# A change to a kernel

A Trainium2 kernel in Tile for eight cores. Each change is traced through the code before it is run; then its result is given, and at the end why.

## The inputs

From the reference program:

~~~python
D_MODEL = 1024
BATCH = 1
SEQ = 1024
DEPTH = 1
DSA_PATTERNS = ((128, 1), (512, 4), (2048, 16))
DSA_GROUPS = 3
DSA_HEADS = 8
DSA_HEAD_DIM = 64
DSA_WIDTH = DSA_HEADS * DSA_HEAD_DIM
DSA_BLOCK = 128
ROPE_THETA = 10000.0
GDN_HEADS = 8
GDN_KEY_DIM = 64
GDN_VAL_DIM = 64
GDN_K_WIDTH = GDN_HEADS * GDN_KEY_DIM
GDN_V_WIDTH = GDN_HEADS * GDN_VAL_DIM
GDN_CONV = 4
GDN_CHUNK = 64
NORM_EPS = 1e-6
IN_SIZES = (
    DSA_GROUPS * 3 * DSA_WIDTH,
    DSA_WIDTH,
    2 * GDN_K_WIDTH + GDN_V_WIDTH,
    GDN_V_WIDTH,
    GDN_HEADS,
    GDN_HEADS,
    D_MODEL,
    D_MODEL,
)
IN_WIDTH = sum(IN_SIZES)
kernel_name = 'hybrid_dilated_attn_gated_deltanet_block'
_drawn_inputs = setup_float32
def setup_float32(seed: int = 0) -> dict:
    key = jax.random.key(0)
    ks = jax.random.split(key, 12)
    f32 = jnp.float32
    x = jax.random.normal(ks[0], (BATCH, SEQ, D_MODEL), f32)
    norm_w = 1.0 + 0.05 * jax.random.normal(ks[1], (DEPTH, D_MODEL), f32)
    w_in = jax.random.normal(ks[2], (DEPTH, D_MODEL, IN_WIDTH), f32) * D_MODEL ** -0.5
    conv_w = jax.random.normal(ks[3], (DEPTH, GDN_CONV, 2 * GDN_K_WIDTH + GDN_V_WIDTH), f32) * GDN_CONV ** -0.5
    a_log = jnp.log(jax.random.uniform(ks[4], (DEPTH, GDN_HEADS), f32, 1.0, 16.0))
    dt_bias = 0.5 * jax.random.normal(ks[5], (DEPTH, GDN_HEADS), f32)
    gdn_norm_w = 1.0 + 0.05 * jax.random.normal(ks[6], (DEPTH, GDN_VAL_DIM), f32)
    w_up_a = jax.random.normal(ks[7], (DEPTH, DSA_WIDTH, D_MODEL), f32) * DSA_WIDTH ** -0.5
    w_up_b = jax.random.normal(ks[8], (DEPTH, GDN_V_WIDTH, D_MODEL), f32) * GDN_V_WIDTH ** -0.5
    w_out = jax.random.normal(ks[9], (DEPTH, D_MODEL, D_MODEL), f32) * D_MODEL ** -0.5
    final_norm_w = 1.0 + 0.05 * jax.random.normal(ks[10], (D_MODEL,), f32)
    return {'x': x, 'norm_w': norm_w, 'w_in': w_in, 'conv_w': conv_w, 'a_log': a_log,
            'dt_bias': dt_bias, 'gdn_norm_w': gdn_norm_w, 'w_up_a': w_up_a, 'w_up_b': w_up_b,
            'w_out': w_out, 'final_norm_w': final_norm_w}
def setup_float32(seed=0):
    import zlib
    import numpy as np
    out = dict(_drawn_inputs(seed))
    spreads = {}
    factors = {'gdn_norm_w': 3.654}
    for name, (base, spread) in spreads.items():
        noise = np.random.default_rng([zlib.crc32(name.encode()), seed]).standard_normal(out[name].shape)
        drawn = base * np.exp(spread * noise) if base else spread * noise
        out[name] = jnp.asarray(drawn.astype(out[name].dtype))
    for name, factor in factors.items():
        out[name] = (out[name] * factor).astype(out[name].dtype)
    return out
def setup_inputs():
    return {k: jnp.asarray(v).astype(jnp.bfloat16) for k, v in setup_float32(0).items()}
~~~

## The kernel

This version passes the check below. Parts that the changes do not touch are left out, as marked.

~~~python
import numpy as np
import ml_dtypes
import concourse.bass as bass
from concourse import mybir
from concourse.libnrt import PhysicalAddress, logical_to_physical_core_id
from concourse.replica_groups import get_dma_mask_from_physical
BF = mybir.dt.bfloat16
F32 = mybir.dt.float32
AF = mybir.ActivationFunctionType
ALU = mybir.AluOpType
GROUPS = [list(range(8))]
EPS = 1e-6
def input_shard_spec():
    return {}
def _consts():
    p = np.arange(128)[:, None]
    f = np.arange(128)[None, :]
    same = (p // 64) == (f // 64)
    ident = (p == f).astype(np.float32)
# ... lines 20 to 26 left out
    ml = (same & (p <= f)).astype(np.float32)
# ... lines 28 to 58 left out
def kernel(tc, ins, outs):
# ... lines 60 to 62 left out
    cb_d = nc.inline_tensor(cbn, "cbf")
    cs_d = nc.inline_tensor(csn, "ccs")
    cf_d = nc.inline_tensor(cfn, "cf32")
    sel_d = nc.inline_tensor(seln, "csel")
    id_d = nc.inline_tensor(idn, "cid")
    w_in = ins["w_in"]
    x_d = ins["x"]
    pid = nc.partition_id()
    from contextlib import ExitStack
    es = ExitStack()
    with es:
        cp = es.enter_context(tc.sbuf_pool(name="const", bufs=1))
        wk = es.enter_context(tc.sbuf_pool(name="work", bufs=1))
        pp = es.enter_context(tc.psum_pool(name="ps", bufs=1))
        def ps(tag, bufs, dt=F32, name=None):
            n = 512 if dt == F32 else 1024
            return pp.tile([128, n], dt, tag=tag, bufs=bufs, name=name or tag)
        CB = cp.tile([128, cbn.shape[1]], BF, name="CB")
        CF = cp.tile([128, cfn.shape[1]], F32, name="CF")
        CS = cp.tile([128, 2048], BF, name="CS")
        X = cp.tile([128, 1024], BF, name="X")
        ident = cp.tile([128, 128], BF, name="ident")
# ... lines 85 to 94 stand in the diff
            w = cp.tile([128, 8, 128], BF, name=f"W{i}")
            for j, off in enumerate((off1, off2)):
                nc.sync.dma_start(
                    out=w[:, :, j * 64:(j + 1) * 64],
                    in_=w_in[0, :, bass.ds(pid * 64 + off, 64)].rearrange("(k p) c -> p k c", p=128))
            WT.append(w)
        def dsa(g, t):
            return g * 1536 + t * 512
# ... lines 103 to 109 stand in the diff
                              in_=ins["conv_w"][0, :, bass.ds(pid * 64 + off, 64)].rearrange("j c -> c j"))
        adt = cp.tile([128, 2], BF, name="adt")
        nc.sync.dma_start(out=adt[:, 0:1], in_=ins["a_log"][0:1, bass.ds(pid, 1)].broadcast_to([128, 1]))
# ... lines 113 to 146 stand in the diff
        bf2 = CB[:, 10 * 128:]
        gsel = bf2[:, 0:32]
        gs = [bf2[:, 32 + r * 128:32 + (r + 1) * 128] for r in range(4)]
        lti, ltr = CF[:, 0:128], CF[:, 128:256]
# ... lines 151 to 156 stand in the diff
        hT = [cp.tile([128, 8, 512 + 128 * b], BF, name=f"hT{b}") for b in range(2)]
        F = [hT[b][:, :, 0:512] for b in range(2)]
        hTa = cp.tile([128, 2, 640], BF, name="hTa")
# ... lines 160 to 174 stand in the diff
            for kc in range(8):
                nc.tensor.transpose(pt[:, kc * 128:(kc + 1) * 128], xs[:, kc * 128:(kc + 1) * 128], ident[:])
            pv = pt[:].rearrange("p (k b t) -> p k b t", k=8, b=2)
            for b in range(2):
                nc.vector.tensor_tensor(hv[b], pv[:, :, b, :], nwt[:].unsqueeze(2).broadcast_to([128, 8, 64]), ALU.mult)
            pb = ps("mm", 2)
            for kc in range(8):
                nc.tensor.matmul(v3(pb[0:16, 0:128], 2), wba[:, kc, :], hTa[:, :, kc * 64:kc * 64 + 64], start=(kc == 0), stop=(kc == 7))
            nc.scalar.activation(hTo[1][0:16, 512:640], pb[0:16, 0:128], AF.Copy)
            nc.vector.tensor_tensor(hTo[1][32:48, 512:640], pb[0:16, 0:128], hTo[1][0:16, 512:640], ALU.subtract)
            with tc.collective(replica_groups=GROUPS, shared_outs=[hT[0][:], hT[1][:]], sems=2) as cc:
                for b in range(2):
                    inc = cc.remote_dma_broadcast_einops(hT[b][:], hTo[b], remote_sem=cc.sems[b], repeat="R p f -> S p R f")
                for b in range(2):
                    cc.wait_inc(cc.sems[b], inc, acquire=[hT[b][:]])
        def proj(i, b):
            p_ = ps("mm", 2)
            for kc in range(8):
                nc.tensor.matmul(v3(p_[:], 8), WT[i - 1][:, kc, :], hT[b][:, :, kc * 64:(kc + 1) * 64],
                                 start=(kc == 0), stop=(kc == 7))
            return p_
        def v3(ap, a):
            return ap.rearrange("p (a b) -> p a b", a=a)
# ... lines 198 to 206 left out
        qT = cp.tile([64, 1024], BF, name="qT")
        gnw = cp.tile([128, 1], F32, name="gnw")
        ba = cp.tile([128, 8, 2], F32, name="ba")
        pba = {}
        def gdn_consts():
            nc.vector.tensor_scalar(cwf[:, 0:4], cwt[:, 0:4], 0.5, None, ALU.mult)
            nc.vector.tensor_scalar(cwf[0:64, 4:8], cwt[0:64, 4:8], 0.5, None, ALU.mult)
            nc.vector.tensor_scalar(gnw[64:128, :], gnwt[64:128, :], 0.5, None, ALU.mult)
            for j in range(4):
                nc.vector.tensor_scalar(dcw[:, j, :], ident, cwf[:, j:j + 1], None, ALU.mult)
                nc.vector.tensor_scalar(dcw[0:64, 4 + j, 0:64], ident[0:64, 0:64], cwf[0:64, 4 + j:5 + j], None, ALU.mult)
        def gdn_proj(b):
            cs = b * 512
# ... lines 220 to 227 left out
            p_ = ps("mm", 2)
# ... lines 229 to 234 left out
        gg = cp.tile([128, 8], F32, name="gg")
        beta = cp.tile([128, 8], F32, name="beta")
        eG = cp.tile([128, 8], F32, name="eG")
        eGr = cp.tile([128, 8], F32, name="eGr")
        def gdn_gates():
# ... lines 240 to 251 left out
            nc.vector.tensor_tensor(y[:], y[:], y2[:], ALU.add)
            nc.vector.tensor_scalar(gg[:], y[:], nea[:], -1.0, ALU.mult, ALU.mult)
            nc.scalar.activation(beta[:], ba[:, :, 0], AF.Tanh, scale=0.5)
            nc.vector.tensor_scalar(beta[:], beta[:], 0.5, 0.5, ALU.mult, ALU.add)
            pg = ps("gd", 3)
            nc.tensor.matmul(pg[:, 0:8], lti, gg[:], start=True, stop=True)
            nc.tensor.matmul(pg[:, 8:16], ltr, gg[:], start=True, stop=True)
            nc.scalar.activation(eG[:], pg[:, 0:8], AF.Exp)
            nc.scalar.activation(eGr[:], pg[:, 8:16], AF.Exp)
        def bc(ap, n):
            return ap.unsqueeze(2).broadcast_to([ap.shape[0], ap.shape[1], n])
        og = cp.tile([128, 1024], BF, name="og")
        S = [None]
        def gdn_half(b):
            cs = b * 512
            pr = slice(4 * b, 4 * b + 4)
            for (dst, rows, raw, j0) in ((sil, 128, craw1, 0), (qT, 64, craw2, 4)):
                pc = ps("gd", 3)
                for j in range(4):
                    nc.tensor.matmul(pc[0:rows, :], dcw[0:rows, j0 + j, 0:rows], raw[:, cs + j:cs + j + 512],
                                     start=(j == 0), stop=(j == 3))
# ... lines 273 to 324 stand in the diff
            pqk = ps("gd", 3)
# ... lines 326 to 344 stand in the diff
            nc.vector.tensor_copy(Q[0][:].rearrange("p a b -> p (a b)"), pt[:, 0:512])
            def mm4(lhs, rhs):
                o = ps("gd", 3)
                for p in range(4):
                    nc.tensor.matmul(o[:, p * 128:(p + 1) * 128], lhs[:, p, :], rhs[:, p, :], start=True, stop=True)
                return o
# ... lines 351 to 378 stand in the diff
                rw = slice(par * 64, par * 64 + 64)
                om = ps("gd", 3)
                for p in range(4):
                    nc.tensor.matmul(om[0:64, p * 64:(p + 1) * 64], UW[rw, p, 0:64], kd[rw, p, :], start=True, stop=True)
                    nc.tensor.matmul(om[0:64, 256 + p * 64:256 + (p + 1) * 64], kd[rw, p, :], UW[rw, p, 64:128], start=True, stop=True)
                mtv = MT[:].rearrange("p (a t) c -> p a t c", t=2)[:, :, par, :]
                div = dI[:].rearrange("p (a t) c -> p a t c", t=2)[:, :, par, :]
                bnv = Bn[:].rearrange("p (a t) c -> p a t c", t=2)[:, :, par, :]
                nc.vector.tensor_tensor(mtv, div, v3(om[0:64, 0:256], 4), ALU.subtract)
                nc.scalar.activation(bnv, v3(om[0:64, 256:512], 4), AF.Copy)
# ... lines 389 to 395 stand in the diff
                Sl.append(S[0])
                sn = wk.tile([64, 64], BF, name="Sst", bufs=18)
                if S[0] is None:
                    nc.vector.tensor_copy(sn[:], Bn[:, n, :])
                else:
                    sp_ = ps("gd", 3)
                    nc.tensor.matmul(sp_[0:64, 0:64], MT[:, n, :], S[0][:], start=True, stop=True)
                    nc.vector.tensor_tensor(sn[:], sp_[0:64, 0:64], Bn[:, n, :], ALU.add)
                S[0] = sn
            oo = ps("gd", 3)
            for p in range(4):
                nc.tensor.matmul(oo[64:128, p * 128:(p + 1) * 128], UW[:, p, 64:128], at[:, p * 128:(p + 1) * 128],
                                 start=(p == 0), stop=False, skip_group_check=True)
            for n in range(8):
# ... lines 410 to 426 stand in the diff
                nc.tensor.matmul(prb[64:128, p * 128:(p + 1) * 128], rob[:, p:p + 1].broadcast_to([128, 64]), ident[:],
                                 start=True, stop=True)
            nc.vector.tensor_tensor(og[64:128, cs:cs + 512], ozs[64:128, :], prb[64:128, :], ALU.mult)
        cosT, sinT = CS[:, 0:1024], CS[:, 1024:2048]
# ... lines 431 to 437 left out
        V0 = cp.tile([128, 8, 64], BF, name="V0")
        V12 = cp.tile([128, 8, 128], BF, name="V12")
        def rope(i, b):
            cs = b * 512
            p_ = proj(i, b)
            raw = wk.tile([128, 512], BF, bufs=2, name="raw")
            nc.scalar.activation(raw[:], p_[:], AF.Copy)
# ... lines 445 to 451 stand in the diff
                nc.vector.tensor_tensor(q2[64:128, cs:cs + 512], pr_[0:64, :], tcs[0:64, :], ALU.add)
                nc.vector.tensor_tensor(k2t[64:128, cs:cs + 512], pr_[64:128, :], tcs[64:128, :], ALU.add)
            else:
                nc.vector.tensor_tensor((qA if i == 3 else kA)[:, cs:cs + 512], pr_[:], tcs[:], ALU.add)
        def m4(ap, b, r):
            return ap[:, b * 512 + r:(b + 1) * 512:4]
        def dsa_v(b):
            cs = b * 512
            p_ = proj(6, b)
            tz = wk.tile([64, 512], BF, name="tza")
            nc.scalar.activation(tz[:], p_[0:64, :], AF.Tanh, scale=0.5)
            nc.vector.scalar_tensor_tensor(zsa[:, cs:cs + 512], tz[:], 1.0, p_[0:64, :], ALU.add, ALU.mult)
            nc.scalar.activation(vdz[64:128, cs:cs + 512], p_[64:128, :], AF.Copy)
            pt = ps("sc", 2, BF)
            for t in range(4):
                nc.tensor.transpose(pt[:, t * 64:(t + 1) * 64], vdz[64:128, cs + t * 128:cs + (t + 1) * 128], ident[64:128, 64:128])
            nc.vector.tensor_copy(V0[:, 4 * b:4 * b + 4, :], v3(pt[:, 0:256], 4))
            p_ = proj(7, b)
            nc.scalar.activation(v12[:, cs:cs + 512].rearrange("p (r a) -> p r a", r=4), p_[:].rearrange("p (a r) -> p r a", r=4), AF.Copy)
            pt = ps("sc", 2, BF)
            for r in range(4):
                nc.tensor.transpose(pt[:, r * 128:(r + 1) * 128], v12[:, cs + r * 128:cs + (r + 1) * 128], ident[:])
            nc.vector.tensor_copy(V12[:, 4 * b:4 * b + 4, :], v3(pt[:, 0:512], 4))
        def dsa_half(b):
            cs = b * 512
            m0 = wk.tile([128, 2, 4], F32, bufs=2, name="m0")
# ... lines 478 to 484 stand in the diff
                    lo = 128 if n == 0 else 0
                    w = 256 - lo
                    k0 = max(n - 1, 0) * 128
                    nc.tensor.matmul(sc[:, 0:w], qA[0:64, n * 128:(n + 1) * 128], kA[0:64, k0:k0 + w], start=True, stop=True)
                    stat = m0
                else:
                    r = i - 4
                    lo, w = (128, 256) if b == 0 else (0, 512)
                    o = 0
                    if b == 1:
                        nc.tensor.matmul(sc[:, 0:128], m4(qA[64:128], b, r), m4(kA[64:128], 0, r), start=True, stop=True)
                        o = 128
                    nc.tensor.matmul(sc[:, o:o + 128], m4(qA[64:128], b, r), m4(kA[64:128], b, r), start=True, stop=True)
                    nc.tensor.matmul(sc[:, o + 128:o + 256], m4(q2[64:128], b, r), m4(k2t[64:128], b, r), start=True, stop=True)
                    if b == 1:
                        nc.tensor.matmul(sc[:, 384:512], m4(q2[64:128], b, r), m4(k2t[64:128], 0, r), start=True, stop=True)
                    stat = m1
                c = i % 4
# ... lines 503 to 511 stand in the diff
                nc.vector.tensor_copy(hl[:, :, 0, :], m_[:])
                nc.vector.tensor_tensor(hl[:, :, 1, :], m_[:], hl[:, :, 0, :], ALU.subtract)
                mh.append(hl)
            e1 = wk.tile([128, 4, 4, 4], BF, name="e1", bufs=2)
            e2 = wk.tile([128, 4, 4, 4], BF, name="e2", bufs=2)
            nc.vector.tensor_tensor(e1[:], mh[0][:].rearrange("p a b c -> p (a b) c").unsqueeze(2).broadcast_to([128, 4, 4, 4]),
                                    em1.unsqueeze(1).unsqueeze(3).broadcast_to([128, 4, 4, 4]), ALU.mult)
            nc.vector.tensor_tensor(e2[:], mh[1][:].rearrange("p a b c -> p (a b) c").unsqueeze(2).broadcast_to([128, 4, 4, 4]),
                                    em2.unsqueeze(1).unsqueeze(3).broadcast_to([128, 4, 4, 4]), ALU.mult)
            pw = ps("sc", 2)
# ... lines 522 to 525 left out
            po_ = wk.tile([128, 2, 2, 4], F32, name="po_", bufs=2)
            pwv = pw[:, 0:32].rearrange("p (f m h c) -> p m h f c", f=2, m=2, h=2)
            pws = wk.tile([128, 32], F32, name="pws", bufs=2)
            nc.vector.tensor_copy(pws[:], pw[:, 0:32])
            pwv = pws[:].rearrange("p (f m h c) -> p m h f c", f=2, m=2, h=2)
            for m_ in range(2):
                nc.vector.tensor_tensor(po_[:, m_, :, :], pwv[:, m_, 0], pwv[:, m_, 1], ALU.add)
            wt = wk.tile([128, 8], F32, bufs=2, name="wt")
            wtb = wk.tile([128, 8], BF, bufs=2, name="wtb")
            d = wk.tile([128, 8], F32, bufs=2, name="d")
            nc.vector.tensor_tensor(d[:, 0:4], po_[:, 0, 1], m0[:, 0], ALU.subtract)
            nc.vector.tensor_tensor(d[:, 4:8], po_[:, 0, 0], m1[:, 0], ALU.subtract)
            nc.scalar.activation(d[:], d[:], AF.Exp)
            nc.vector.tensor_tensor(d[:, 0:4], po_[:, 1, 1], d[:, 0:4], ALU.mult)
            nc.vector.tensor_tensor(d[:, 4:8], po_[:, 1, 0], d[:, 4:8], ALU.mult)
            nc.vector.tensor_tensor(d[:, 0:4], d[:, 0:4], m0[:, 1], ALU.add)
            nc.vector.tensor_tensor(d[:, 4:8], d[:, 4:8], m1[:, 1], ALU.add)
# ... lines 543 to 573 stand in the diff
                nc.tensor.matmul(pb[64:128, i:512:4], wtb[:, 4 + i:5 + i].broadcast_to([128, 64]), ident[:], start=True, stop=True)
            wb = wk.tile([128, 512], BF, name="wb")
            nc.scalar.activation(wb[:], pb[:], AF.Copy)
            tt = wk.tile([128, 512], BF, name="tt")
            nc.vector.tensor_tensor(tt[:], oT[:], wb[:], ALU.mult)
            t1 = wk.tile([64, 512], BF, name="t1")
            nc.vector.tensor_copy(t1[:], tt[64:128, :])
            nc.vector.tensor_tensor(t1[:], t1[:], tt[0:64, :], ALU.add)
            nc.vector.tensor_tensor(og[0:64, cs:cs + 512], t1[:], zsa[:, cs:cs + 512], ALU.mult)
# ... lines 583 to 590 stand in the diff
                        nc.tensor.matmul(v3(p_[:, c * 128:(c + 1) * 128], 2), wg[c4][:, kc, c * 128:(c + 1) * 128],
                                         hTa[:, :, kc * 64:kc * 64 + 64], start=(kc == 0), stop=(kc == 7))
                nc.scalar.activation(tg[:, c4 * 4:(c4 + 1) * 4, :].rearrange("p a b -> p (a b)"), p_[:], AF.Tanh, scale=0.5)
        EV = [cp.tile([128, 8, 64], BF, name=f"EV{b}") for b in range(2)]
        def exchange(b):
            with tc.collective(replica_groups=GROUPS, shared_outs=[EV[b][:]], sems=1) as cc:
                (r,) = cc.sems
                inc = cc.remote_dma_broadcast_einops(EV[b][:], v3(og[:, b * 512:(b + 1) * 512], 8), remote_sem=r,
                                                     rearrange="R P S F -> S P R F")
                cc.wait_inc(r, inc, acquire=[EV[b][:]])
        def tail(b):
            ev = EV[b]
            ya = ps("mm", 2)
            yb = ps("mm", 2)
# ... lines 605 to 626 stand in the diff
            nc.tensor.matmul(pf[:, 0:1], pairm, s1[:], start=True, stop=True)
# ... lines 628 to 634 stand in the diff
                for arm in tc.SwitchCoreId([mybir.EngineType.Pool]):
                    me = arm.logical % 8
                    base = arm.logical - me
                    ph = logical_to_physical_core_id(base, arm.node_id_4)
                    pa = PhysicalAddress.from_phys(ph)
                    cc.remote_dma(F[b][:, me, :], yo[:], remote_sem=r, pid=pa.pnc, routing_id=pa.rid,
# ... lines 641 to 643 left out
                                  for q in range(8))
                        cc.wait_inc(r, tot, acquire=[F[b]])
            for ch in range(2):
# ... lines 647 to 654 stand in the diff
        gdn_half(0)
        gdn_proj(1)
        gdn_half(1)
        for b in range(2):
# ... lines 659 to 666 stand in the diff
~~~

## The check

Each version is built for the chip and then run in the instruction-level simulator with its race detector on. The run must end, and the outputs must be finite and agree with the reference within bounds. A version can fail by a data race, a semaphore race, a deadlock, NaN or inf, wrong values, a read of memory that it has not written, or a refusal by the build. The simulator fills memory that was never written with NaN and refuses most reads of bytes that still belong to an earlier tile. Tile gives a tile its slot at its first write; tiles of one tag take their slots in the order in which the code first writes them, while other ready work may be reordered; a deadlock over slots is found when the kernel is built. The race detector takes semaphore waits and drains, with what follows from them, as order. Queue order serves between TensorE's matmuls and transposes, except in the row-tile case below; on another engine it does not order a compute instruction's write after an earlier compute instruction's read, whatever the distance. It also counts as data races, when nothing orders them, two engines on one PSUM bank and 32-partition quadrant, reads included; two matmuls from different row tiles of one tiling mode into one bank and quadrant; and two Pool instructions in which different Q7 cores both read or both write the same 16 partitions, the cores being counted from each operand's start partition. A wait on an engine's compute instruction covers its earlier compute instructions. Most reads of SBUF or PSUM bytes last written under another tensor's name are refused, padding included.

## Change 1, to the kernel above

~~~diff
--- before.py
+++ after.py
@@ -85,10 +85,10 @@
         selt = cp.tile([48, 2], BF, name="selt")
         nwt = cp.tile([128, 8], BF, name="nwt")
         wba = cp.tile([128, 8, 16], BF, name="wba")
+        nc.sync.dma_start(out=X[0:64, :], in_=x_d[0, bass.ds(pid * 64, 64), :])
+        nc.scalar.dma_start(out=X[64:128, :], in_=x_d[0, bass.ds(pid * 64 + 512, 64), :])
         nc.scalar.dma_start(out=ident[:], in_=id_d[:, :])
         nc.scalar.dma_start(out=nwt[:], in_=ins["norm_w"][0, :].rearrange("(k p) -> p k", p=128))
-        nc.sync.dma_start(out=X[0:64, :], in_=x_d[0, bass.ds(pid * 64, 64), :])
-        nc.scalar.dma_start(out=X[64:128, :], in_=x_d[0, bass.ds(pid * 64 + 512, 64), :])
         nc.sync.dma_start(out=wba[:], in_=w_in[0, :, 7168:7184].rearrange("(k p) c -> p k c", p=128))
         WT = []
         def load_w(i, off1, off2):
@@ -103,7 +103,6 @@
         load_w(1, 5632, 6144)
         load_w(2, 5120, 6656)
         nc.scalar.dma_start(out=selt[:], in_=sel_d[bass.ds(pid, 1), :, :].rearrange("o p c -> (o p) c"))
-        nc.scalar.dma_start(out=CB[:], in_=cb_d[:, :])
         cwt = cp.tile([128, 8], BF, name="cwt")
         for rows, c0, off in ((slice(0, 64), 0, 512), (slice(64, 128), 0, 1024), (slice(0, 64), 4, 0)):
             nc.sync.dma_start(out=cwt[rows, c0:c0 + 4],
@@ -113,34 +112,6 @@
         nc.sync.dma_start(out=adt[:, 1:2], in_=ins["dt_bias"][0:1, bass.ds(pid, 1)].broadcast_to([128, 1]))
         gnwt = cp.tile([128, 1], BF, name="gnwt")
         nc.sync.dma_start(out=gnwt[64:128, :], in_=ins["gdn_norm_w"][0, :].unsqueeze(1))
-        nc.sync.dma_start(out=CF[:], in_=cf_d[:, :])
-        load_w(3, dsa(0, 0), dsa(1, 0))
-        load_w(4, dsa(0, 1), dsa(1, 1))
-        nc.sync.dma_start(out=CS[:], in_=cs_d[:, :])
-        load_w(5, dsa(2, 0), dsa(2, 1))
-        load_w(6, 4608, dsa(0, 2))
-        load_w(7, dsa(1, 2), dsa(2, 2))
-        wg = {}
-        def load_wg(j):
-            wgj = wk.tile([128, 8, 512], BF, tag="wg", bufs=2, name="wg")
-            wg[j] = wgj
-            nc.sync.dma_start(out=wg[j][:], in_=w_in[0, :, 7184 + j * 512:7184 + (j + 1) * 512].rearrange("(k p) c -> p k c", p=128))
-        load_wg(0)
-        load_wg(1)
-        wup = cp.tile([128, 8, 1024], BF, name="wup")
-        nc.sync.dma_start(out=wup[0:64, :, :], in_=ins["w_up_a"][0].rearrange("(r p) c -> p r c", p=64))
-        nc.sync.dma_start(out=wup[64:128, :, :], in_=ins["w_up_b"][0].rearrange("(r p) c -> p r c", p=64))
-        wout = cp.tile([128, 8, 1024], BF, name="wout")
-        nc.sync.dma_start(out=wout[:], in_=ins["w_out"][0].rearrange("(k p) c -> p k c", p=128))
-        xo = cp.tile([128, 2, 512], BF, name="xo")
-        fw = cp.tile([128, 512], BF, name="fw")
-        for b in range(2):
-            for ch in range(2):
-                nc.sync.dma_start(out=xo[ch * 64:(ch + 1) * 64, b, :],
-                                  in_=x_d[0, bass.ds(pid * 64 + b * 512, 64), ch * 512:(ch + 1) * 512])
-        for ch in range(2):
-            nc.sync.dma_start(out=fw[ch * 64:(ch + 1) * 64, :],
-                              in_=ins["final_norm_w"][ch * 512:(ch + 1) * 512].unsqueeze(0).broadcast_to([64, 512]))
         I = lambda k: CB[:, k * 128:(k + 1) * 128]
         perm, u1, ml, md, mf = (I(k) for k in range(1, 6))
         amask = CB[:, 6 * 128:10 * 128]
@@ -151,6 +122,9 @@
         em1, em2 = CF[:, 256:260], CF[:, 260:264]
         pairm = CF[:, 264:392]
         nhalf = cp.tile([128, 16], F32, name="nhalf")
+        half = cp.tile([128, 4], F32, name="half")
+        nc.gpsimd.memset(half[:], 0.5)
+        warm = cp.tile([128, 1], F32, name="warm")
         nc.gpsimd.memset(nhalf[:], -0.5)
         onesb = cp.tile([128, 64], BF, name="onesb")
         nc.gpsimd.memset(onesb[:], 1.0)
@@ -160,15 +134,52 @@
         hTo = [hTa[:, 0, 0:512], hTa[:, 1, :]]
         nc.gpsimd.memset(hTa[:, 1, 512:640], 0.0)
         hv = [hTa[:, b, 0:512].rearrange("p (k t) -> p k t", k=8) for b in range(2)]
+        wg = {}
+        xo = cp.tile([128, 2, 512], BF, name="xo")
+        fw = cp.tile([128, 512], BF, name="fw")
+        wout = []
+        wup = []
+        def late_loads():
+            nc.scalar.activation(CB[0:1, 0:1], hTa[0:1, 1, 512:513], AF.Copy)
+            nc.sync.dma_start(out=CB[:], in_=cb_d[:, :])
+            nc.sync.dma_start(out=CF[:], in_=cf_d[:, :])
+            load_w(3, dsa(0, 0), dsa(1, 0))
+            load_w(4, dsa(0, 1), dsa(1, 1))
+            nc.sync.dma_start(out=CS[:], in_=cs_d[:, :])
+            load_w(5, dsa(2, 0), dsa(2, 1))
+            load_w(6, 4608, dsa(0, 2))
+            load_w(7, dsa(1, 2), dsa(2, 2))
+            def load_wg(j):
+                wgj = wk.tile([128, 8, 512], BF, tag="big", bufs=5, name=f"wg{j}")
+                wg[j] = wgj
+                nc.sync.dma_start(out=wg[j][:], in_=w_in[0, :, 7184 + j * 512:7184 + (j + 1) * 512].rearrange("(k p) c -> p k c", p=128))
+            for j in range(4):
+                load_wg(j)
+            for ch in range(2):
+                wt_ = wk.tile([128, 8, 512], BF, tag="big", bufs=5, name=f"wup{ch}")
+                wup.append(wt_)
+                for lo, wn in ((0, "w_up_a"), (64, "w_up_b")):
+                    nc.sync.dma_start(out=wt_[lo:lo + 64, :, :], in_=ins[wn][0, :, ch * 512:(ch + 1) * 512].rearrange("(r p) c -> p r c", p=64))
+            for ch in range(2):
+                wt_ = wk.tile([128, 8, 512], BF, tag="big", bufs=5, name=f"wout{ch}")
+                wout.append(wt_)
+                nc.sync.dma_start(out=wt_[:], in_=ins["w_out"][0, :, ch * 512:(ch + 1) * 512].rearrange("(k p) c -> p k c", p=128))
+            for b in range(2):
+                for ch in range(2):
+                    nc.sync.dma_start(out=xo[ch * 64:(ch + 1) * 64, b, :],
+                                      in_=x_d[0, bass.ds(pid * 64 + b * 512, 64), ch * 512:(ch + 1) * 512])
+            for ch in range(2):
+                nc.sync.dma_start(out=fw[ch * 64:(ch + 1) * 64, :],
+                                  in_=ins["final_norm_w"][ch * 512:(ch + 1) * 512].unsqueeze(0).broadcast_to([64, 512]))
         def prologue():
+            nc.scalar.activation(warm[:], half[:, 0:1], AF.Exp)
             xs = cp.tile([128, 1024], BF, name="xs")
             jx = wk.tile([128, 512], BF, tag="th", bufs=2, name="jx")
             jy = wk.tile([128, 512], BF, tag="tz", bufs=2, name="jy")
             ssx = cp.tile([128, 4], F32, name="ssx")
-            nc.scalar.activation(jx[:], X[:, 0:512], AF.Square, accum_out=ssx[:, 0:1])
-            nc.vector.tensor_tensor_reduce(jy[:], X[:, 512:1024], X[:, 512:1024], 1.0, 0.0, ALU.mult, ALU.add, ssx[:, 1:2])
+            nc.scalar.activation(jx[:], X[:, 0:512], AF.Square, scale=1.0 / 32, accum_out=ssx[:, 0:1])
+            nc.vector.tensor_tensor_reduce(jy[:], X[:, 512:1024], X[:, 512:1024], 1.0 / 1024, EPS, ALU.mult, ALU.add, ssx[:, 1:2])
             nc.vector.tensor_tensor(ssx[:, 2:3], ssx[:, 0:1], ssx[:, 1:2], ALU.add)
-            nc.vector.tensor_scalar(ssx[:, 2:3], ssx[:, 2:3], 1.0 / 1024, EPS, ALU.mult, ALU.add)
             nc.gpsimd.tensor_tensor(ssx[:, 3:4], ssx[:, 2:3], nhalf[:, 0:1], ALU.pow)
             nc.vector.tensor_scalar(xs[:], X[:], ssx[:, 3:4], None, ALU.mult)
             pt = ps("sc", 2, BF)
@@ -273,52 +284,56 @@
                 th = wk.tile([128, 512], BF, bufs=2, name="th")
                 nc.scalar.activation(th[0:rows, :], pc[0:rows, :], AF.Tanh)
                 nc.vector.scalar_tensor_tensor(dst[:, cs:cs + 512], th[0:rows, :], 1.0, pc[0:rows, :], ALU.add, ALU.mult)
-            sqk = wk.tile([64, 512], BF, name="sqk")
-            sqq = wk.tile([64, 512], BF, name="sqq")
+            sqk = wk.tile([64, 512], BF, bufs=1, name="sqk")
+            sqq = wk.tile([64, 512], BF, bufs=1, name="sqq")
             nc.vector.tensor_tensor(sqk[:], sil[0:64, cs:cs + 512], sil[0:64, cs:cs + 512], ALU.mult)
-            nc.gpsimd.tensor_tensor(sqq[:], qT[:, cs:cs + 512], qT[:, cs:cs + 512], ALU.mult)
-            gm = wk.tile([128, 4, 128], BF, name="gm")
-            nc.gpsimd.tensor_tensor(gm[:], ml.unsqueeze(1).broadcast_to([128, 4, 128]), bc(gg[:, pr], 128), ALU.mult)
+            nc.vector.tensor_tensor(sqq[:], qT[:, cs:cs + 512], qT[:, cs:cs + 512], ALU.mult)
+            gm = wk.tile([128, 4, 128], BF, bufs=1, name="gm")
+            for p in range(4):
+                nc.vector.tensor_scalar(gm[:, p, :], ml, gg[:, 4 * b + p:4 * b + p + 1], None, ALU.mult)
             gmf = gm[:].rearrange("p a b -> p (a b)")
             pe_ = ps("gd", 3)
             nc.tensor.matmul(pe_[:], u1, gmf, start=True, stop=True)
-            E = wk.tile([128, 512], BF, name="E")
+            E = wk.tile([128, 512], BF, bufs=2, name="E")
             nc.scalar.activation(E[:], pe_[:], AF.Exp)
+            Em = wk.tile([128, 512], BF, name="Em", bufs=2)
+            nc.gpsimd.tensor_tensor(v3(Em[:], 4), v3(E[:], 4), ml.unsqueeze(1).broadcast_to([128, 4, 128]), ALU.mult)
             pgb = ps("gd", 3)
             nc.tensor.matmul(pgb[0:64, :], onesb[:], gmf, start=True, stop=True)
-            eGb = wk.tile([64, 512], BF, name="eGb")
+            eGb = wk.tile([64, 512], BF, bufs=2, name="eGb")
             nc.scalar.activation(eGb[:], pgb[0:64, :], AF.Exp)
-            qd = wk.tile([64, 512], BF, name="qd")
+            qd = wk.tile([64, 512], BF, bufs=2, name="qd")
             nc.vector.tensor_tensor(qd[:], qT[:, cs:cs + 512], eGb[:], ALU.mult)
             pn = ps("gd", 3)
             for p in range(4):
                 nc.tensor.matmul(pn[:, p:p + 1], sqk[:, p * 128:(p + 1) * 128], onesb[0:64, 0:1], start=True, stop=True)
                 nc.tensor.matmul(pn[:, 4 + p:5 + p], sqq[:, p * 128:(p + 1) * 128], onesb[0:64, 0:1], start=True, stop=True)
-            vk = wk.tile([128, 4], F32, name="vk")
-            vq = wk.tile([128, 4], F32, name="vq")
-            rk = wk.tile([128, 4], F32, name="rk")
-            irk = wk.tile([128, 4], F32, name="irk")
-            cc_ = wk.tile([128, 4], F32, name="cc_")
+            vk = wk.tile([128, 4], F32, bufs=2, name="vk")
+            vq = wk.tile([128, 4], F32, bufs=2, name="vq")
+            rk = wk.tile([128, 4], F32, bufs=2, name="rk")
+            irk = wk.tile([128, 4], F32, bufs=2, name="irk")
+            cc_ = wk.tile([128, 4], F32, bufs=2, name="cc_")
             nc.vector.tensor_scalar(vk[:], pn[:, 0:4], EPS, None, ALU.add)
             nc.vector.tensor_scalar(vq[:], pn[:, 4:8], EPS, 64 * EPS, ALU.add, ALU.mult)
-            nc.gpsimd.tensor_tensor(rk[:], vk[:], nhalf[:, 0:4], ALU.pow)
-            nc.vector.tensor_tensor(irk[:], vk[:], rk[:], ALU.mult)
-            nc.vector.tensor_tensor(cc_[:], rk[:], rk[:], ALU.mult)
-            nc.vector.tensor_tensor(cc_[:], cc_[:], beta[:, pr], ALU.mult)
+            nc.gpsimd.tensor_tensor(irk[:], vk[:], half[:, 0:4], ALU.pow)
+            nc.vector.reciprocal(rk[:], vk[:])
+            nc.vector.tensor_tensor(cc_[:], rk[:], beta[:, pr], ALU.mult)
             pk = ps("gd", 3, BF)
             for p in range(4):
                 nc.tensor.transpose(pk[:, p * 128:(p + 1) * 128], sil[:, cs + p * 128:cs + (p + 1) * 128], ident[:])
             pk3 = v3(pk[:, 0:512], 4)
-            R = wk.tile([128, 4, 128], BF, name="R")
-            kd = wk.tile([128, 4, 64], BF, name="kd")
+            R = wk.tile([128, 4, 128], BF, bufs=2, name="R")
+            kd = wk.tile([128, 4, 64], BF, bufs=2, name="kd")
             nc.vector.tensor_tensor(R[:, :, 0:64], pk3[:, :, 0:64], bc(eG[:, pr], 64), ALU.mult)
-            nc.vector.tensor_tensor(R[:, :, 64:128], pk3[:, :, 64:128], bc(irk[:], 64), ALU.mult)
+            vt = wk.tile([128, 4, 64], BF, name="vt", bufs=2)
+            nc.scalar.activation(vt[:], pk3[:, :, 64:128], AF.Copy)
+            nc.gpsimd.tensor_tensor(R[:, :, 64:128], vt[:], bc(irk[:], 64), ALU.mult)
             nc.vector.tensor_tensor(kd[:], pk3[:, :, 0:64], bc(eGr[:, pr], 64), ALU.mult)
             pkk = ps("gd", 3)
             for p in range(4):
                 ks = sil[0:64, cs + p * 128:cs + (p + 1) * 128]
                 nc.tensor.matmul(pkk[:, p * 128:(p + 1) * 128], ks, ks, start=True, stop=True)
-            L = wk.tile([128, 4, 128], BF, name="L")
+            L = wk.tile([128, 4, 128], BF, bufs=2, name="L")
             for p in range(4):
                 nc.vector.scalar_tensor_tensor(L[:, p, :], pkk[:, p * 128:(p + 1) * 128], cc_[:, p:p + 1],
                                                E[:, p * 128:(p + 1) * 128], ALU.mult, ALU.mult)
@@ -326,19 +341,18 @@
             for p in range(4):
                 nc.tensor.matmul(pqk[:, p * 128:(p + 1) * 128], sil[0:64, cs + p * 128:cs + (p + 1) * 128],
                                  qT[:, cs + p * 128:cs + (p + 1) * 128], start=True, stop=True)
-            at = wk.tile([128, 512], BF, name="at")
-            nc.vector.tensor_tensor(at[:], pqk[:], E[:], ALU.mult)
-            nc.gpsimd.tensor_tensor(v3(at[:], 4), v3(at[:], 4), ml.unsqueeze(1).broadcast_to([128, 4, 128]), ALU.mult)
+            at = wk.tile([128, 512], BF, bufs=2, name="at")
+            nc.vector.tensor_tensor(at[:], pqk[:], Em[:], ALU.mult)
             b4 = lambda m: m.unsqueeze(1).broadcast_to([128, 4, 128])
             P = [None] * 5
             Q = [None] * 5
-            Fm = wk.tile([128, 4, 128], BF, name="Fm")
-            P[0] = wk.tile([128, 4, 128], BF, tag="P", bufs=2, name="P0")
-            Q[0] = wk.tile([128, 4, 128], BF, tag="Q", bufs=2, name="Q0")
+            Fm = wk.tile([128, 4, 128], BF, bufs=2, name="Fm")
+            P[0] = wk.tile([128, 4, 128], BF, tag="P", bufs=4, name="P0")
+            Q[0] = wk.tile([128, 4, 128], BF, tag="Q", bufs=4, name="Q0")
             nc.vector.tensor_tensor(P[0][:], L[:], b4(md), ALU.mult)
             nc.gpsimd.tensor_tensor(Fm[:], L[:], b4(mf), ALU.mult)
-            Xc = wk.tile([128, 4, 128], BF, name="Xa")
-            nc.gpsimd.tensor_tensor(Xc[:], P[0][:], b4(ident[:]), ALU.add)
+            Xc = wk.tile([128, 4, 128], BF, bufs=2, name="Xa")
+            nc.vector.tensor_tensor(Xc[:], P[0][:], b4(ident[:]), ALU.add)
             pt = ps("gd", 3, BF)
             for p in range(4):
                 nc.tensor.transpose(pt[:, p * 128:(p + 1) * 128], P[0][:, p, :], ident[:])
@@ -351,28 +365,28 @@
             f = lambda t_: t_[:].rearrange("p a b -> p (a b)")
             for m in range(4):
                 o = mm4(P[m], Q[m])
-                Q[m + 1] = wk.tile([128, 4, 128], BF, tag="Q", bufs=2, name="Qn")
+                Q[m + 1] = wk.tile([128, 4, 128], BF, tag="Q", bufs=4, name="Qn")
                 nc.scalar.activation(f(Q[m + 1]), o[:], AF.Copy)
                 if m < 3:
                     o = mm4(Q[m], P[m])
-                    P[m + 1] = wk.tile([128, 4, 128], BF, tag="P", bufs=2, name="Pn")
+                    P[m + 1] = wk.tile([128, 4, 128], BF, tag="P", bufs=4, name="Pn")
                     nc.scalar.activation(f(P[m + 1]), o[:], AF.Copy)
                 o = mm4(Q[m + 1], Xc)
-                Xn = wk.tile([128, 4, 128], BF, name=f"X{'ba'[m % 2]}")
+                Xn = wk.tile([128, 4, 128], BF, bufs=2, name=f"X{'ba'[m % 2]}")
                 nc.vector.tensor_tensor(f(Xn), o[:], f(Xc), ALU.add)
                 Xc = Xn
             o = mm4(Xc, R)
-            Y0 = wk.tile([128, 4, 128], BF, name="Y0")
+            Y0 = wk.tile([128, 4, 128], BF, bufs=1, name="Y0")
             nc.scalar.activation(f(Y0), o[:], AF.Copy)
             o = mm4(Fm, Y0)
-            R2 = wk.tile([128, 4, 128], BF, name="R2")
+            R2 = wk.tile([128, 4, 128], BF, bufs=1, name="R2")
             nc.vector.tensor_tensor(f(R2), o[:], f(R), ALU.add)
             o = mm4(Xc, R2)
-            UW = wk.tile([128, 4, 128], BF, name="UW")
+            UW = wk.tile([128, 4, 128], BF, bufs=2, name="UW")
             nc.vector.tensor_tensor(UW[:], v3(o[:], 4), bc(cc_[:], 128), ALU.mult)
-            MT = wk.tile([64, 8, 64], BF, name="MT")
-            Bn = wk.tile([64, 8, 64], F32, name="Bn")
-            dI = wk.tile([64, 8, 64], BF, name="dI")
+            MT = wk.tile([64, 8, 64], BF, bufs=2, name="MT")
+            Bn = wk.tile([64, 8, 64], F32, bufs=2, name="Bn")
+            dI = wk.tile([64, 8, 64], BF, bufs=1, name="dI")
             decs = v3(eGb[:], 8)[:, :, 63]
             nc.gpsimd.tensor_tensor(dI[:], ident[0:64, 0:64].unsqueeze(1).broadcast_to([64, 8, 64]), bc(decs, 64), ALU.mult)
             for par in range(2):
@@ -389,7 +403,7 @@
             oq = ps("gd", 3)
             for p in range(4):
                 nc.tensor.matmul(oq[0:64, p * 128:(p + 1) * 128], UW[:, p, 0:64], at[:, p * 128:(p + 1) * 128], start=True, stop=True)
-            Qt = wk.tile([64, 512], BF, name="Qt")
+            Qt = wk.tile([64, 512], BF, bufs=2, name="Qt")
             nc.vector.tensor_tensor(Qt[:], qd[:], oq[0:64, :], ALU.subtract)
             Sl = []
             for n in range(8):
@@ -410,17 +424,16 @@
                 if Sl[n] is not None:
                     nc.tensor.matmul(oo[64:128, n * 64:(n + 1) * 64], Sl[n][:], Qt[:, n * 64:(n + 1) * 64],
                                      start=False, stop=(n == 7), skip_group_check=True)
-            sqo = wk.tile([128, 512], BF, name="sqo")
+            sqo = wk.tile([128, 512], BF, bufs=1, name="sqo")
             nc.scalar.activation(sqo[64:128, :], oo[64:128, :], AF.Square)
             pso = ps("gd", 3)
             for p in range(4):
                 nc.tensor.matmul(pso[:, p:p + 1], sqo[64:128, p * 128:(p + 1) * 128], onesb[64:128, 0:1], start=True, stop=True)
-            ro = wk.tile([128, 4], F32, name="ro")
-            rob = wk.tile([128, 4], BF, name="rob")
+            ro = wk.tile([128, 4], F32, bufs=2, name="ro")
+            rob = wk.tile([128, 4], BF, bufs=2, name="rob")
             nc.vector.scalar_tensor_tensor(ro[:], pso[:, 0:4], 1.0 / 64, vq[:], ALU.mult, ALU.add)
-            nc.gpsimd.tensor_tensor(ro[:], ro[:], nhalf[:, 0:4], ALU.pow)
-            nc.vector.tensor_copy(rob[:], ro[:])
-            ozs = wk.tile([128, 512], BF, name="ozs")
+            nc.gpsimd.tensor_tensor(rob[:], ro[:], nhalf[:, 0:4], ALU.pow)
+            ozs = wk.tile([128, 512], BF, bufs=1, name="ozs")
             nc.vector.scalar_tensor_tensor(ozs[64:128, :], oo[64:128, :], gnw[64:128, :], zs[64:128, cs:cs + 512], ALU.mult, ALU.mult)
             prb = ps("gd", 3)
             for p in range(4):
@@ -445,7 +458,7 @@
             tcs = wk.tile([128, 512], BF, bufs=2, name="tcs")
             tsn = wk.tile([128, 512], BF, bufs=2, name="tsn")
             nc.vector.tensor_tensor(tsn[:], raw[:], sinT[:, cs:cs + 512], ALU.mult)
-            nc.gpsimd.tensor_tensor(tcs[:], raw[:], cosT[:, cs:cs + 512], ALU.mult)
+            nc.vector.tensor_tensor(tcs[:], raw[:], cosT[:, cs:cs + 512], ALU.mult)
             pr_ = ps("mm", 2)
             nc.tensor.matmul(pr_[:], perm, tsn[:], start=True, stop=True)
             if i == 5:
@@ -478,7 +491,8 @@
             m1 = wk.tile([128, 2, 4], F32, bufs=2, name="m1")
             nm = wk.tile([128, 8], F32, bufs=2, name="nm")
             Pt = {}
-            for i in range(8):
+            oT = ps("oT", 1)
+            def score(i):
                 sc = ps("sc", 2)
                 if i < 4:
                     n = 4 * b + i
@@ -503,9 +517,39 @@
                 sm = wk.tile([128, 512], F32, tag="sm", bufs=2, name="sm")
                 nc.vector.tensor_tensor_reduce(sm[:, 0:w], sc[:, 0:w], amask[:, lo:lo + w], 0.125, -3e38, ALU.add, ALU.max, stat[:, 0, c:c + 1])
                 nc.vector.tensor_scalar(nm[:, i:i + 1], stat[:, 0, c:c + 1], -1.0, None, ALU.mult)
-                pt = wk.tile([128, 512], BF, name="pexp", bufs=9)
+                pt = wk.tile([128, 512], BF, name="pexp", bufs=4)
                 nc.scalar.activation(pt[:, 0:w], sm[:, 0:w], AF.Exp, bias=nm[:, i:i + 1], accum_out=stat[:, 1, c:c + 1])
                 Pt[i] = (pt, w)
+            def pv(i):
+                pt, w = Pt[i]
+                pT = ps("mm", 2, BF)
+                for j in range(w // 128):
+                    nc.tensor.transpose(pT[:, j * 128:(j + 1) * 128], pt[:, j * 128:(j + 1) * 128], ident[:])
+                ptT = wk.tile([128, 512], BF, name="ptT", bufs=3)
+                if i % 2 == 0:
+                    nc.vector.tensor_copy(ptT[:, 0:w], pT[:, 0:w])
+                else:
+                    nc.scalar.activation(ptT[:, 0:w], pT[:, 0:w], AF.Copy)
+                if i < 4:
+                    n = 4 * b + i
+                    kts = [V0[:, max(n - 1, 0) + j, :] for j in range(w // 128)]
+                    o = oT[0:64, i * 128:(i + 1) * 128]
+                else:
+                    r = i - 4
+                    o = oT[64:128, r:512:4]
+                    if b == 0:
+                        kts = [V12[:, r, 0:64], V12[:, r, 64:128]]
+                    else:
+                        kts = [V12[:, r, 0:64], V12[:, 4 + r, 0:64], V12[:, 4 + r, 64:128], V12[:, r, 64:128]]
+                for j, vt in enumerate(kts):
+                    nc.tensor.matmul(o, vt, ptT[:, j * 128:(j + 1) * 128], start=(i % 4 == 0 and j == 0),
+                                     stop=(i % 4 == 3 and j == len(kts) - 1), skip_group_check=True)
+            for i in range(8):
+                score(i)
+                if i >= 2:
+                    pv(i - 2)
+            pv(6)
+            pv(7)
             mh = []
             for m_, nm_ in ((m0, "mh0"), (m1, "mh1")):
                 hl = wk.tile([128, 2, 2, 4], BF, name=nm_, bufs=2)
@@ -543,31 +587,6 @@
             nc.vector.tensor_scalar(d[:], d[:], 2.0, None, ALU.mult)
             nc.vector.reciprocal(wt[:], d[:])
             nc.vector.tensor_copy(wtb[:], wt[:])
-            oT = ps("oT", 1)
-            for i in range(8):
-                pt, w = Pt[i]
-                pT = ps("sc", 2, BF)
-                for j in range(w // 128):
-                    nc.tensor.transpose(pT[:, j * 128:(j + 1) * 128], pt[:, j * 128:(j + 1) * 128], ident[:])
-                ptT = wk.tile([128, 512], BF, name="ptT", bufs=3)
-                if i % 2 == 0:
-                    nc.vector.tensor_copy(ptT[:, 0:w], pT[:, 0:w])
-                else:
-                    nc.scalar.activation(ptT[:, 0:w], pT[:, 0:w], AF.Copy)
-                if i < 4:
-                    n = 4 * b + i
-                    kts = [V0[:, max(n - 1, 0) + j, :] for j in range(w // 128)]
-                    o = oT[0:64, i * 128:(i + 1) * 128]
-                else:
-                    r = i - 4
-                    o = oT[64:128, r:512:4]
-                    if b == 0:
-                        kts = [V12[:, r, 0:64], V12[:, r, 64:128]]
-                    else:
-                        kts = [V12[:, r, 0:64], V12[:, 4 + r, 0:64], V12[:, 4 + r, 64:128], V12[:, r, 64:128]]
-                for j, vt in enumerate(kts):
-                    nc.tensor.matmul(o, vt, ptT[:, j * 128:(j + 1) * 128], start=(i % 4 == 0 and j == 0),
-                                     stop=(i % 4 == 3 and j == len(kts) - 1), skip_group_check=True)
             pb = ps("sc", 2)
             for i in range(4):
                 nc.tensor.matmul(pb[0:64, i * 128:(i + 1) * 128], wtb[:, i:i + 1].broadcast_to([128, 64]), ident[:], start=True, stop=True)
@@ -583,8 +602,6 @@
         tg = cp.tile([128, 16, 128], BF, name="tg")
         def gates():
             for c4 in range(4):
-                if c4 >= 2:
-                    load_wg(c4)
                 p_ = ps("mm", 2)
                 for c in range(4):
                     for kc in range(8):
@@ -605,22 +622,22 @@
             for c in range(8):
                 for R in range(8):
                     for lo, y in ((0, ya), (64, yb)):
-                        nc.tensor.matmul(y[:, c * 64:(c + 1) * 64], wup[lo:lo + 64, R, c * 128:(c + 1) * 128],
+                        nc.tensor.matmul(y[:, c * 64:(c + 1) * 64], wup[c // 4][lo:lo + 64, R, c % 4 * 128:(c % 4 + 1) * 128],
                                          ev[lo:lo + 64, R, :], start=(R == 0), stop=(R == 7))
-            mA = wk.tile([128, 8, 64], BF, tag="UW", name="mA")
-            mB = wk.tile([128, 8, 64], BF, tag="R2", name="mB")
-            mT = wk.tile([128, 8, 64], BF, tag="Y0", name="mT")
+            mA = wk.tile([128, 8, 64], BF, tag="UW", bufs=2, name="mA")
+            mB = wk.tile([128, 8, 64], BF, tag="R2", bufs=1, name="mB")
+            mT = wk.tile([128, 8, 64], BF, tag="Y0", bufs=1, name="mT")
             nc.vector.scalar_tensor_tensor(mA[:], tg[:, 0:8, b * 64:(b + 1) * 64], 1.0, v3(ya[:], 8), ALU.add, ALU.mult)
             nc.vector.scalar_tensor_tensor(mB[:], tg[:, 8:16, b * 64:(b + 1) * 64], 1.0, v3(yb[:], 8), ALU.add, ALU.mult)
             nc.vector.tensor_tensor(mT[:], mA[:], mB[:], ALU.add)
             po = ps("mm", 2)
             for c in range(8):
                 for ch in range(2):
-                    nc.tensor.matmul(po[ch * 64:(ch + 1) * 64, :], mT[:, c, :], wout[:, c, ch * 512:(ch + 1) * 512],
+                    nc.tensor.matmul(po[ch * 64:(ch + 1) * 64, :], mT[:, c, :], wout[ch][:, c, :],
                                      start=(c == 0), stop=(c == 7), skip_group_check=True)
-            y = wk.tile([128, 512], F32, tag="Bn", name="yy")
+            y = wk.tile([128, 512], F32, tag="Bn", bufs=2, name="yy")
             nc.vector.scalar_tensor_tensor(y[:], po[:], 0.5, xo[:, b, :], ALU.mult, ALU.add)
-            jk = wk.tile([128, 512], BF, tag="sqo", name="jk")
+            jk = wk.tile([128, 512], BF, tag="sqo", bufs=1, name="jk")
             s1 = wk.tile([128, 1], F32, bufs=2, name="s1")
             nc.scalar.activation(jk[:], y[:], AF.Square, accum_out=s1[:])
             pf = ps("mm", 2)
@@ -628,7 +645,7 @@
             rr = wk.tile([128, 1], F32, bufs=2, name="rr")
             nc.vector.tensor_scalar(rr[:], pf[:, 0:1], 1.0 / 1024, EPS, ALU.mult, ALU.add)
             nc.gpsimd.tensor_tensor(rr[:], rr[:], nhalf[:, 0:1], ALU.pow)
-            yo = wk.tile([128, 512], BF, tag="ozs", name="yo")
+            yo = wk.tile([128, 512], BF, tag="ozs", bufs=1, name="yo")
             nc.vector.scalar_tensor_tensor(yo[:], y[:], rr[:], fw[:], ALU.mult, ALU.mult)
             with tc.collective(replica_groups=GROUPS, shared_outs=[F[b]], sems=1, alternate_barrier_sems=True) as cc:
                 (r,) = cc.sems
@@ -647,8 +664,11 @@
                 nc.sync.dma_start(
                     out=out_d[0, b * 512:(b + 1) * 512, ch * 512:(ch + 1) * 512].rearrange("(r i) c -> i r c", r=8),
                     in_=F[b][ch * 64:(ch + 1) * 64, :, :])
-        prologue()
-        gdn_consts()
+        E_ = mybir.EngineType
+        with tc.manual_schedule(engines={E_.DVE, E_.Activation, E_.Pool}):
+            prologue()
+            late_loads()
+            gdn_consts()
         gdn_proj(0)
         gdn_ba()
         gdn_gates()
@@ -659,8 +679,9 @@
             for i in (3, 4, 5):
                 rope(i, b)
             dsa_v(b)
+            if b == 1:
+                gates()
             dsa_half(b)
-        gates()
         for b in range(2):
             exchange(b)
             tail(b)
~~~

### Trace

1. Hunks in order.
   - The X loads move first.
   - CB, CF, W3..W7, CS, wg, wup, wout, xo and fw move into `late_loads`. wg, wup and wout share tag "big" with 5 slots for 8 tiles.
   - New `half` and `warm`.
   - The norm's scale and EPS are folded into its reductions.
   - `gdn_half` gets more slots, `Em`, `vt` and a new rk/irk, and several ops change engine.
   - rope's `tcs` goes to VectorE.
   - `dsa_half` splits into `score`/`pv`; pT moves to PSUM tag "mm", and pexp goes from 9 slots to 4.
   - `tail` indexes the split weights.
   - The first three calls sit in `manual_schedule`, and `gates` moves before `dsa_half(1)`.

2. Late constants: does anything read CB or CF too early? `nc.scalar.activation(CB[0:1, 0:1], hTa[0:1, 1, 512:513], AF.Copy)` reads a byte pair zeroed by the Pool memset and rewritten by `hTo[1][0:16, 512:640]`. It is one partition in and one out, both bf16 in SBUF. The CB DMA overwrites that element, a same-tile dependency that Tile tracks. In the printed lines, `prologue` uses ident, nwt, wba and X, none of which is late. `gdn_consts` uses cwt, gnwt and ident. `u1`, `ml`, `lti` and the masks are used only after the DMAs in code order.

3. Norm: `scale=1.0 / 32` inside Square gives x²/1024 summed over the first half. The VectorE reduction multiplies by 1/1024 and starts from EPS. Is that argument really a start value? In `score` the same position holds -3e38 with `ALU.max`, which fits a start value, and the earlier 0.0 fits too. The sum is mean(x²)+EPS, the old value after its removed `tensor_scalar`. `warm` reads `half`, which was memset beforehand, and is itself never read.

4. Tag "big": the first writes run wg0, wg1, wg2, wg3, wup0 (five slots), then wup1, wout0, wout1. wup1 needs wg0 released, wout0 needs wg1, and wout1 needs wg2. The last readers are the matmuls of `gates`, c4=0, 1, 2. Is there a cycle? `gates` needs wg0..3 and hTa, plus "mm" banks. In code order its inputs wg0..3 come before wup1, behind CB, CF, W3, W4, CS, W5..W7. In code order, behind wup1 stand wout, xo, fw and the output stores, all first needed in `tail` or after it. If sync stalls on wup1's slot, rope, `dsa_v` and `gates` still have their weights. `wup` is first read in `tail(0)`, after `gates`. No cycle appears.

5. Does the manual block close one? It lists VectorE, ScalarE and Pool. The waiting DMA is on sync, which is not listed, and no listed engine inside the block reads wup1. In the listed order, ScalarE's CB write follows its pb copy, and of the loads `gdn_consts` waits only on early ones. A cycle would need the builder to finish the whole block before later work; no printed line says so. This remains a residual risk.

6. Space, in bytes per partition.
   - Const: CB 3648, CF 1568, CS 4096, X 2048, ident+wba+nwt 528, W 14336, hT 18432, hTa 2560, xo+fw 3072, xs 2048.
   - Const, continued: sil, craw1, craw2, qT, zs, dcw, og 14352; qA, kA, q2, k2t 8192; vdz, v12, zsa 6144; V0+V12 3072; tg 4096; EV 2048. With small tiles this is about 91100. Shapes whose declarations are left out are taken from their use.
   - "big" is 5×8192 = 40960.
   - Work: th+tz 4096; sqk, sqq, gm 3072; E, Em, eGb, qd 8192; R, kd, vt 4096; L, at, Fm 6144; P+Q 8192; Xa+Xb 4096; Y0+R2 2048; UW+MT 4096; Bn+dI 5120; Qt+Sst 4352; sqo+ozs 2048; raw, tcs, tsn 6144; tza, sm, pexp, ptT 12288; wb, tt, t1 3072. That is 77056, plus about 2100 of small tiles.
   - The total is near 211200. The Trainium skill's SBUF page gives about 208 KiB usable, 212992 bytes. It fits by under 2 KiB, with some estimated small tiles.

7. `gdn_half` values: `irk` = vk^0.5 replaces vk·vk^-0.5. `rk` = 1/vk and `cc_` = beta/vk replace rk²·beta. These are equal. `gm` uses scalar column 4b+p, for b=1 columns 4..7, as `pr` did. `at = pqk*Em` with Em = E*ml is the old product reassociated. Could E be inf and meet a zero of ml? The exponent is the same, and the old form also multiplied E by ml's zeros, so that hazard is unaltered.

8. New operands: Pool's `irk` reads vk and half; `Em` reads E and ml; `R[:, :, 64:128]` reads vt and irk; `rob` reads ro and nhalf. All are SBUF, which meets the PSUM page's rule that GpSimd has no access to PSUM. `vt` is a ScalarE copy out of `pk`, while VectorE reads the same bank for R and kd. Can they collide? Tile orders any same-bank pair of two engines within a tensor, and `pk` is one tensor. R's two column halves are disjoint, and `mm4(Xc, R)` follows both. Pool operands start at partition 0, so equal partitions fall to equal cores.

9. Slots in `gdn_half`: Q has five tiles per half over 4 slots. Q4 takes Q0's slot after `mm4(P[0], Q[0])` and `mm4(Q[0], P[0])`, both earlier in code. Xa has three tiles per half over 2; the third, at m=3, reuses the first's slot, last read at m=0. UW/Bn agree on 2 slots with mA/yy, and sizes match: 1024 and 2048 bytes.

10. `dsa_half` trips: i=0 and 1 only score; i=2 scores and runs pv(0); i=7 runs pv(5); pv(6) and pv(7) follow. At score(4), pexp needs slot 0, last read by pv(0) two trips earlier. At i=7 the live tiles are 5, 6, 7. Four suffice.

11. PSUM: tags sc 2, mm 2, gd 3, oT 1 make 8 banks. Each pT in "mm" is freed by its copy to ptT, and three ptT slots rotate. Does holding oT from pv(0) block anything? oT is freed by `tt`, which needs `wb` from a "sc" bank; pw and the scores release "sc" without needing oT. For b=1, pv(0) merely waits for `tt` of b=0. The start flags still fall at pv(0) and pv(4), on quadrants 0-1 and 2-3 respectively, so neither clears the other's bits.

12. `tail`: c=0 reads `wup[0]` columns 0:128, c=3 columns 384:512, c=7 `wup[1]` columns 384:512. Rows r·64+p match both source matrices. `wout[ch][:, c, :]` equals the old column slice. All partitions of each tile are written by its own DMAs.

13. Weighing: no certain fault emerges. The riskiest new access is the wup1 DMA into wg0's slot, closed by `if b == 1: gates()` standing before `tail` with every gate input loaded ahead of it. Next come the narrow space margin and the effect of `manual_schedule` on that waiting DMA. The forecast is a pass, with a build-time slot deadlock or space refusal as the main alternatives.

Verdict before the run: it passes the check (chance of passing: 70 in 100).

### Result

The version passed the check.

## Why change 1 passed

A near version deadlocked:

~~~text
concourse.bass_interp.DeadlockException: Deadlock detected!
Tile pexp_1072 (needed by I-1073, InstActivation from kernel.py::520) is waiting for a slot of tag 'pexp' (without tag= or offset=, a tile's tag is its name) of pool 'work' (bufs=4); all of that tag's slots are held by pexp_1043, pexp_1050, pexp_1057, pexp_1064.
Tile sm_1085 (needed by I-1086, InstCustomDveAnt from kernel.py::517) is waiting for a slot of tag 'sm' (without tag= or offset=, a tile's tag is its name) of pool 'work' (bufs=2); all of that tag's slots are held by sm_1069, sm_1077.
[cut]
~~~

From that version to this one:

~~~diff
--- before.py
+++ after.py
@@ -492,5 +492,6 @@
             nm = wk.tile([128, 8], F32, bufs=2, name="nm")
             Pt = {}
-            for i in range(8):
+            oT = ps("oT", 1)
+            def score(i):
                 sc = ps("sc", 2)
                 if i < 4:
@@ -520,4 +521,34 @@
                 nc.scalar.activation(pt[:, 0:w], sm[:, 0:w], AF.Exp, bias=nm[:, i:i + 1], accum_out=stat[:, 1, c:c + 1])
                 Pt[i] = (pt, w)
+            def pv(i):
+                pt, w = Pt[i]
+                pT = ps("mm", 2, BF)
+                for j in range(w // 128):
+                    nc.tensor.transpose(pT[:, j * 128:(j + 1) * 128], pt[:, j * 128:(j + 1) * 128], ident[:])
+                ptT = wk.tile([128, 512], BF, name="ptT", bufs=3)
+                if i % 2 == 0:
+                    nc.vector.tensor_copy(ptT[:, 0:w], pT[:, 0:w])
+                else:
+                    nc.scalar.activation(ptT[:, 0:w], pT[:, 0:w], AF.Copy)
+                if i < 4:
+                    n = 4 * b + i
+                    kts = [V0[:, max(n - 1, 0) + j, :] for j in range(w // 128)]
+                    o = oT[0:64, i * 128:(i + 1) * 128]
+                else:
+                    r = i - 4
+                    o = oT[64:128, r:512:4]
+                    if b == 0:
+                        kts = [V12[:, r, 0:64], V12[:, r, 64:128]]
+                    else:
+                        kts = [V12[:, r, 0:64], V12[:, 4 + r, 0:64], V12[:, 4 + r, 64:128], V12[:, r, 64:128]]
+                for j, vt in enumerate(kts):
+                    nc.tensor.matmul(o, vt, ptT[:, j * 128:(j + 1) * 128], start=(i % 4 == 0 and j == 0),
+                                     stop=(i % 4 == 3 and j == len(kts) - 1), skip_group_check=True)
+            for i in range(8):
+                score(i)
+                if i >= 2:
+                    pv(i - 2)
+            pv(6)
+            pv(7)
             mh = []
             for m_, nm_ in ((m0, "mh0"), (m1, "mh1")):
@@ -557,29 +588,4 @@
             nc.vector.reciprocal(wt[:], d[:])
             nc.vector.tensor_copy(wtb[:], wt[:])
-            oT = ps("oT", 1)
-            for i in range(8):
-                pt, w = Pt[i]
-                pT = ps("sc", 2, BF)
-                for j in range(w // 128):
-                    nc.tensor.transpose(pT[:, j * 128:(j + 1) * 128], pt[:, j * 128:(j + 1) * 128], ident[:])
-                ptT = wk.tile([128, 512], BF, name="ptT", bufs=3)
-                if i % 2 == 0:
-                    nc.vector.tensor_copy(ptT[:, 0:w], pT[:, 0:w])
-                else:
-                    nc.scalar.activation(ptT[:, 0:w], pT[:, 0:w], AF.Copy)
-                if i < 4:
-                    n = 4 * b + i
-                    kts = [V0[:, max(n - 1, 0) + j, :] for j in range(w // 128)]
-                    o = oT[0:64, i * 128:(i + 1) * 128]
-                else:
-                    r = i - 4
-                    o = oT[64:128, r:512:4]
-                    if b == 0:
-                        kts = [V12[:, r, 0:64], V12[:, r, 64:128]]
-                    else:
-                        kts = [V12[:, r, 0:64], V12[:, 4 + r, 0:64], V12[:, 4 + r, 64:128], V12[:, r, 64:128]]
-                for j, vt in enumerate(kts):
-                    nc.tensor.matmul(o, vt, ptT[:, j * 128:(j + 1) * 128], start=(i % 4 == 0 and j == 0),
-                                     stop=(i % 4 == 3 and j == len(kts) - 1), skip_group_check=True)
             pb = ps("sc", 2)
             for i in range(4):
~~~

The likeliest break is the exponent tile: `pt = wk.tile([128, 512], BF, name="pexp", bufs=4)` serves eight tiles per half. A slot returns only after its tile's transposes in `pv`. The line that keeps this right is `if i >= 2:` with `pv(i - 2)` inside the score loop. Before score(4), pv(0) and pv(1) already stand in code, so the fifth tile can take tile 0's slot. score(7) needs tile 3's, read by pv(3) at i=5.

The near version wrote all eight scores first. Its message shows it: pexp_1072, the fifth tile, waits while pexp_1043, pexp_1050, pexp_1057 and pexp_1064 hold every slot. Then sm_1069 and sm_1077 stay held, and sm_1085 waits.

The transposes could not run ahead, likely because their `pT = ps("sc", 2, BF)` came in tag order after the remaining scores and `pw`, and `pw` needs the maxima and sums of all eight (the message is cut before this). Here pT uses "mm" as well; whether the interleaving alone would suffice is not run.

The deciding rule, from the statement of Tile under "The check": tiles of one tag are first written in code order, and a slot cycle is found at build. The kernel before the change had the late loop too, protected by `bufs=9`.

On a chip. No chip run of this version is shown, and a pass in the simulator leaves that open.

The trace in hindsight. The forecast was right. Step 10 decided it: pexp slot 0 is read by pv(0) at i=2, before score(4) at i=4, and at i=7 three tiles are live. Step 11 adds that pT leaves "sc" and that the scores do not need oT; recounted, tile 3's transposes run with ptT's three slots, so this holds.

Step 6 recounts to 40960 for "big" and 77056 for the work tiles, but leans on declarations that are left out. Step 3 took the reduction's start value from how `score` uses it, and step 5 left `manual_schedule` as a guess. The pass settles the space doubt and the wait of wup1 on wg0's slot, for the build and the simulator. It does not settle the start value: an EPS of 1e-6 beside a mean square near 1 is too small for the comparison to show whether it was added. Step 13 ranked the wup1 load riskiest, whereas the near version's failure was at pexp.

To carry over. When a pool tag's buffer count is cut below the tiles one loop produces, check that the reads releasing the oldest tile stand before the first write that reuses its slot, and that those reads' own output tiles are not queued in a tag behind the blocked work.
